# A change to a kernel

A Trainium2 kernel in Tile. Each change is traced through the code before it is run; then its result is given, and at the end why.

## The inputs

From the reference program:

~~~python
D_MODEL = 1024
BATCH = 1
SEQ = 512
DEPTH = 1
DEC_BATCH = 8
DEC_SEQ = 4
PAST_LEN = 2048
PAGE_SIZE = 128
RW_HEAD = 64
RW_HEADS = (D_MODEL // 2) // RW_HEAD
RW_WIDTH = RW_HEADS * RW_HEAD
W_LORA = 64
A_LORA = 64
G_LORA = 128
RW_GN_EPS = 64e-5
RW_SHIFT = 3 * RW_WIDTH + W_LORA + A_LORA + G_LORA
NSA_HEAD = 64
NSA_HEADS = (D_MODEL // 2) // NSA_HEAD
NSA_KV = 2
NSA_HPG = NSA_HEADS // NSA_KV
NSA_WIDTH = NSA_HEADS * NSA_HEAD
NSA_KV_COLS = NSA_KV * NSA_HEAD
NSA_SCALE = NSA_HEAD ** -0.5
CMP_STRIDE = 16
CMP_LEN = 2 * CMP_STRIDE
CMP_HID = 128
SEL_BLOCK = 64
SEL_TOPK = 16
WINDOW = 512
Q_BLOCK = 128
D_FF = 2816
N_IN = RW_SHIFT + NSA_WIDTH + 6 * NSA_KV_COLS + 3 * NSA_HEADS + 2 * D_MODEL
ALPHA = (2 * DEPTH) ** 0.25
BETA = (8 * DEPTH) ** -0.25
LN_EPS = 1e-5
NEG_INF = -1e30
BIG = 1e9
kernel_name = 'hybrid_rwkv7_nsa_macaron_deepnorm_step'
~~~

The reference program's inputs, by name, type and shape:

~~~text
x_prompt: float32 [1, 512, 1024]
x_sample: float32 [8, 4, 1024]
c_prompt: float32 [1, 1024]
c_sample: float32 [8, 1024]
cache_kv_cmp: float32 [1, 160, 128, 2, 2, 64]
cache_kv_sel: float32 [1, 160, 128, 2, 2, 64]
state_kv_win: float32 [1, 8, 512, 2, 2, 64]
state_wkv: float32 [1, 8, 8, 64, 64]
state_shift: float32 [1, 8, 1792]
page_table: int32 [8, 16]
w_ada: float32 [1, 1024, 9216]
b_ada: float32 [1, 9216]
ln_g: float32 [1, 3, 1024]
ln_b: float32 [1, 3, 1024]
ffn_w_gate: float32 [1, 2, 1024, 2816]
ffn_w_up: float32 [1, 2, 1024, 2816]
ffn_w_down: float32 [1, 2, 2816, 1024]
w_in: float32 [1, 1024, 5144]
b_in: float32 [1, 5144]
rw_mu: float32 [1, 1792]
rw_w0: float32 [1, 512]
rw_w2: float32 [1, 64, 512]
rw_a0: float32 [1, 512]
rw_a2: float32 [1, 64, 512]
rw_g2: float32 [1, 128, 512]
rw_k_k: float32 [1, 512]
rw_k_a: float32 [1, 512]
rw_r_k: float32 [1, 8, 64]
rw_ln_w: float32 [1, 512]
rw_ln_b: float32 [1, 512]
nsa_phi_pe: float32 [1, 2, 32, 64]
nsa_phi_w1: float32 [1, 2, 32, 64, 128]
nsa_phi_w2: float32 [1, 2, 128, 64]
w_out_a: float32 [1, 512, 1024]
w_out_b: float32 [1, 512, 1024]
w_o: float32 [1, 1024, 1024]
~~~

## The kernel

This version passes the check below. Parts that the changes do not touch are left out, as marked.

~~~python
import math
from contextlib import ExitStack
import numpy as np
import concourse.bass as bass
import concourse.tile as tile
from concourse import mybir
F32 = mybir.dt.float32
F32R = mybir.dt.float32r
I32 = mybir.dt.int32
AF = mybir.ActivationFunctionType
ALU = mybir.AluOpType
AX = mybir.AxisListType
PSUM = bass.MemoryType.PSUM
D = 1024
KT = D // 128
NP = 512
NB = 8
NT = 4
NS = NB * NT
TOK = NP + NS
# ... lines 21 to 45 left out
FF_PARTS = [(0, 8), (8, 15), (15, 22)]
def _constants():
    p = np.arange(128)
    c = {}
    c["ident"] = np.eye(128)
    c["ones_d"] = np.full((128, 128), 1.0 / D)
    same64 = (p[:, None] // 64) == (p[None, :] // 64)
    c["blk"] = same64 * 1.0
    c["blkm"] = same64 / 64.0
    incl = same64 & (p[:, None] <= p[None, :])
    strict = same64 & (p[:, None] < p[None, :])
    c["tri"] = np.concatenate([incl, strict], 1) * 1.0
    s = p % 64
    t = np.arange(64)
    c["mA"] = (s[:, None] < t[None, :]) * 1.0
    c["mE"] = (s[:, None] <= t[None, :]) * 1.0
    c["m16"] = ((s[:, None] // 16 == t[None, :] // 16) & (s[:, None] < t[None, :])) * 1.0
    sel = np.zeros((128, 15, 128))
    for k in range(15):
        sel[16 * (p // 16) + k, k, p] = 1.0
    c["sel16"] = sel.reshape(128, -1)
    t16 = np.arange(16)
    c["i16"] = (p[:, None] % 16 == t16[None, :]) * 1.0
    c["mX32"] = ((p[:, None] % 32) // 16 == np.arange(2)[None, :]) * 1.0
    t32 = np.arange(32)
    c["mW"] = ((p[:, None] % 32 >= 16) & (t32[None, :] < 16)) * 1.0
    c["i64"] = (s[:, None] == t[None, :]) * 1.0
    c["diag"] = np.where(p[None, :] <= p[:, None], 0.0, NEG)
    n = np.arange(32)
    ok = np.stack([(16 * n[None, :] + 31 <= 128 * qt + p[:, None]) & (n[None, :] < 31) for qt in range(4)], 1)
    c["cmask"] = np.where(ok, 0.0, NEG).reshape(128, -1)
    c["cvalid"] = (ok * 1.0).reshape(128, -1)
    q32 = p % 32
    sb = (q32[:, None] // 4 == t32[None, :] // 4)
    c["tri4"] = np.concatenate([sb & (q32[:, None] <= t32[None, :]), sb & (q32[:, None] < t32[None, :])], 1) * 1.0
# ... lines 81 to 87 stand in the diff
    rt = (p % 16) // 4
    new = []
    for r in range(2):
        m = (t32[None, :] // 4 == 4 * r + b4[:, None]) & (t32[None, :] % 4 <= rt[:, None])
        new.append(np.where(m, 0.0, NEG))
    c["newmask"] = np.concatenate(new, 1)
    c["winmask"] = np.where(np.arange(4)[None, :] > rt[:, None], 0.0, NEG)
    c["gsum"] = (p[:, None] // 4 == p[None, :] // 4) * 1.0
    rr = []
    for r in range(2):
        rr.append((q32[:, None] // 4 == 4 * r + b4[None, :]) & (q32[:, None] % 4 == rt[None, :]))
    c["grow"] = np.concatenate(rr, 1) * 1.0
    hd = (p % 32) // 16 * 4 + p % 4
    c["gparts"] = (q32[:, None] == np.arange(24)[None, :]) * 1.0
    c["hmask"] = np.repeat(hd[:, None] == np.arange(8)[None, :], 3, 1) * 1.0
    groups = {"g": ["ident"], "s": ["ones_d"],
              "a": ["diag", "cmask", "cvalid", "gparts"],
              "q": ["newmask", "winmask", "gsum", "grow", "hmask"],
              "r": ["tri", "blk", "tri4"],
              "t": ["mA", "mE", "m16", "sel16", "i16", "mX32", "mW", "i64", "mG4", "i32", "bmask", "blkm"]}
    offs, span, cols, o = {}, {}, [], 0
    for gname, names in groups.items():
        o0 = o
        for k in names:
            v = np.asarray(c[k], np.float32).reshape(128, -1)
            offs[k] = (gname, o - o0, o - o0 + v.shape[1])
            cols.append(v)
            o += v.shape[1]
        span[gname] = (o0, o)
    return np.ascontiguousarray(np.concatenate(cols, 1)), offs, span
CONSTS, COFF, CSPAN = _constants()
def build(tc, I, O, upto=99, dbg=None):
    nc = tc.nc
    V, S, T, G, SY = nc.vector, nc.scalar, nc.tensor, nc.gpsimd, nc.sync
    es = ExitStack()
# ... lines 123 to 142 left out
    def sm(shape=(128, 512), tag="sm"):
        return smp.tile([128, 512], F32, tag=tag, name=nm("sm"))
    def mm():
        return mmp.tile([128, 2, 512], F32, tag="mm", name=nm("mm"))
    def evict(out, in_):
        cnt["ev"] += 1
        if cnt["ev"] % 2:
            S.copy(out, in_)
        else:
            V.tensor_copy(out, in_)
    def mul(out, a, b):
        V.tensor_tensor(out, a, b, ALU.mult)
    def add(out, a, b):
        V.tensor_tensor(out, a, b, ALU.add)
    def sub(out, a, b):
        V.tensor_tensor(out, a, b, ALU.subtract)
    def stt(out, a, s, b, o0, o1):
        V.scalar_tensor_tensor(out, a, s, b, o0, o1)
    def ts(out, a, s1, s2, o0=ALU.mult, o1=ALU.add):
        V.tensor_scalar(out, a, s1, s2, o0, o1)
    def act(out, in_, f, bias=None, scale=1.0, accum_out=None):
# ... lines 164 to 168 left out
        S.activation(out, in_, f, scale=scale, **kw)
    def dump(name, ap):
        if dbg is not None and name in dbg:
# ... lines 172 to 181 left out
    def C(k):
        g_, a, b = COFF[k]
        return cgrp[g_][:, a:b]
# ... lines 185 to 208 left out
    def load_raw(src, eng=None):
        raw = wp.tile([128, wn], F32, tag="raw", name=nm("raw"), bufs=4)
        a, b = src.shape[1], src.shape[2]
        v = raw[:, :a * b].rearrange("p (a b) -> p a b", a=a)
        (eng or SY).dma_start(v, src)
        return v
    def split(raw, hl=None):
# ... lines 216 to 219 left out
        hi, lo = hl
        hv = hi[:, :a * b].rearrange("p (a b) -> p a b", a=a)
        lv = lo[:, :a * b].rearrange("p (a b) -> p a b", a=a)
        S.copy(hv, raw)
        sub(lv, raw, hv.bitcast(F32))
        return hv, lv
    def load_w(src, hl=None):
        return split(load_raw(src), hl)
    def wview(w, r0, r1, c0, c1):
        return w[r0:r1, c0:c1].rearrange("(k p) n -> p k n", p=128)
    def dense(ps, w, xs, nk, m=128, cut=272):
        hv, lv = w
        cols = [(0, 0, cut), (1, cut, TOK - cut)]
        for k in range(nk):
            xh, xl = xs(k)
            for j, (ww, xx) in enumerate(((hv, xh), (hv, xl), (lv, xh))):
# ... lines 236 to 238 left out
    def dense_half(pss, ws, xs, nk, c0, n):
        for k in range(nk):
            xh, xl = xs(k)
            for ps, (hv, lv) in zip(pss, ws):
                for j, (ww, xx) in enumerate(((hv, xh), (hv, xl), (lv, xh))):
# ... lines 244 to 259 left out
    def gather(b):
        raws[b] = []
        for c in range(4):
            graw = p0.tile([128, 1024], F32, tag="graw", name=nm("graw"), bufs=G_BUFS)
            ins = G.indirect_dma_start(out=graw, out_offset=None, in_=ctab,
# ... lines 265 to 272 left out
    for a in range(4):
        (SY if a % 2 else S).dma_start(pt[32 * a:32 * a + 32],
# ... lines 275 to 278 left out
    for a in range(4):
        G.iota(p31i[32 * a:32 * a + 32], [[0, 1]], base=a, channel_multiplier=4)
    V.tensor_scalar(p31i, p31i, 31, None, ALU.bitwise_and)
    V.tensor_scalar(idx, pt, 32, None, ALU.mult)
# ... lines 283 to 286 left out
    ident = C("ident")
    def c_prep(b, c):
# ... lines 289 to 293 left out
        ins = S.copy(xh[:, c], tr)
        cuts[b] = ins.ins
        (G if c in (C_POOL if b else C_POOL0) else V).tensor_tensor(xl[:, c], tr, xh[:, c].bitcast(F32), ALU.subtract)
# ... lines 297 to 305 left out
    G.memset(peT[:, 32:], 0.0)
    SY.dma_start(peT[:, 0:32], I["phi_pet"])
    pbs = sm()
    for v in range(2):
        for o in range(2):
            if v == 0:
                raw = load_raw(w1t[v, o])
            else:
                with tc.issue_after(halved):
                    raw = load_raw(w1t[v, o], S)
            cut = S.copy(w1h[:, v, o], raw).ins
            halved = cut if v == 0 else halved
            W1_ENG(V, G).tensor_tensor(w1l[:, v, o], raw, w1h[:, v, o].bitcast(F32), ALU.subtract)
            for jj in range(8):
                c, q = 16 * v + 8 * o + jj, 32 * (jj % 4)
                T.matmul(pbs[q:q + 32, 128 * v:128 * v + 128], peT[:, c:c + 32], raw[:, jj, :],
                         start=(o == 0 and jj < 4), stop=(o == 1 and jj > 3), tile_position=(0, q))
# ... lines 323 to 325 left out
    for v in range(2):
        T.matmul(pbs[:, 4 * v:4 * v + 4], pbr[:, 128 * v:128 * v + 128],
                 ident.rearrange("p (a b) -> p a b", a=4)[:, :, 0], start=True, stop=True)
    V.tensor_reduce(pebias, pbs[:, 0:8].rearrange("p (v a) -> p v a", v=2), AX.X, ALU.add)
    gather(1)
    def c_mm(b, v, jj):
# ... lines 332 to 336 left out
        for o in range(2):
            for j, (ww, xx) in enumerate(((w1h, xh), (w1l, xh), (w1h, xl))):
# ... lines 339 to 351 left out
    def c_out(b, ge, tile_=c_tile):
        ps = sm()
# ... lines 354 to 359 left out
        S.dma_start(kcd[:, :, b, :], kv.rearrange("p (v n) -> p v n", v=2))
# ... lines 361 to 377 left out
    V.tensor_copy(onesr, C("ones_d"))
# ... lines 379 to 383 left out
    def rows(dst, r, src, n):
        SY.dma_start(dst[r:r + n, :], src.rearrange("(r p) -> r p", p=128))
# ... lines 386 to 401 left out
    for h in range(2):
# ... lines 403 to 405 left out
        for j in range(7):
            T.transpose(tps[:, j * NB:(j + 1) * NB], sh_raw[:, j * 128:(j + 1) * 128], ident[:NB, :NB])
# ... lines 408 to 412 left out
    for k in range(KT):
        T.transpose(tps[:, k * 9:k * 9 + 9], sil[:, k * 128:(k + 1) * 128], ident[:9, :9])
# ... lines 415 to 417 left out
    T.transpose(tps[:, 0:120], rv0[0:120, :], ident[:120, :120])
    T.transpose(tps[:, 128:206], rv1[0:78, :], ident[:78, :78])
    V.tensor_copy(pv[:, 0:120], tps[:, 0:120])
    V.tensor_copy(pv[:, 128:206], tps[:, 128:206])
    ts(hpv[:, 0:4], pcol(A0, 4), 0.5, None, ALU.mult, ALU.bypass)
    ts(hpv[:, 4:8], pcol(KA_, 4), 0.5, None, ALU.mult, ALU.bypass)
    ts(hpv[:, 8:12], pcol(KA_, 4), -0.5, 1.0)
    ts(hmg, pcol(BMG, 16), 0.5, None, ALU.mult, ALU.bypass)
    ts(qb8, pcol(BQ, 4), 0.125, None, ALU.mult, ALU.bypass)
    w_ada = I["w_ada"][0]
    def ada(mods, pool_, tag):
        nq = 2 * len(mods)
        hold = {}
        def step(k):
# ... lines 432 to 434 left out
            for i, m in enumerate(mods):
                for h in range(2):
                    q = 2 * i + h
                    T.matmul(hold["ps"][32 * q:32 * q + 32, :], silT[:, k, :], raws_[i][:, h * 512:(h + 1) * 512],
                             start=(k == 0), stop=(k == KT - 1), tile_position=(0, 32 * q))
# ... lines 440 to 450 left out
        def finish():
            np_ = 32 * nq
            row = pool_.tile([128, D], F32, tag=tag, name=nm(tag), bufs=4)[:, 0:512]
            S.copy(row[:np_], hold["ps"][:np_])
            ps2 = sm()
            p2v = ps2.rearrange("p (c q n) -> p c q n", c=4, q=4)
            for c in range(4):
                T.transpose(p2v[:, c, 0:nq, :].rearrange("p q n -> p (q n)"), row[:np_, c * 128:(c + 1) * 128],
                            ident[:np_, :np_])
            for i, m in enumerate(mods):
                for h in range(2):
                    add(modT[:, m, 4 * h:4 * h + 4, :], p2v[:, :, 2 * i + h, 0:9],
                        pv[:, B_ADA + m * 8 + 4 * h:B_ADA + m * 8 + 4 * h + 4].unsqueeze(2).to_broadcast([128, 4, 9]))
# ... lines 464 to 466 left out
                if m in (2, 5, 8):
                    ts(mv, mv, 1.0, 0.5 / ALPHA, ALU.add, ALU.mult)
        return [lambda k=k: both(k) for k in range(KT + 1)] + [finish]
    def x_in(qt):
        m = 128 if qt < 4 else NS
        xr = wp.tile([128, D], F32, tag="raw", name=nm("raw"), bufs=4)
        src = I["x_prompt"][0, qt * 128:(qt + 1) * 128, :] if qt < 4 else I["x_sample"].rearrange("b t d -> (b t) d")
        SY.dma_start(xr[:m], src)
        for hf in range(2):
            tps = sm()
            for c in range(4):
                k = 4 * hf + c
                T.transpose(tps[:, c * 128:c * 128 + m], xr[:m, k * 128:(k + 1) * 128], ident[:m, :m])
# ... lines 480 to 482 left out
    def sel_rows():
        G.iota(p64i, [[0, 1]], base=0, channel_multiplier=1)
        with tc.issue_after(cuts[2]):
            for h in range(2):
                S.dma_start(pt8[64 * h:64 * h + 64].rearrange("p (c b) -> p c b", c=8),
                            bass.AP(ptab.tensor, NB * h, [[0, 64], [2 * NB, 8], [1, NB]]))
        with tc.issue_after(preps[5, 0]):
            V.tensor_scalar(p64i, p64i, 63, None, ALU.bitwise_and)
            V.tensor_scalar(idx8, pt8, 64, None, ALU.mult)
# ... lines 492 to 507 left out
    def mod_sample(out, x, sc, sh, k):
        V.tensor_tensor(bt(out), bt(x), modT[:, sc, k, 1:9].unsqueeze(2).to_broadcast([128, NB, NT]), ALU.mult)
        V.tensor_tensor(bt(out), bt(out), modT[:, sh, k, 1:9].unsqueeze(2).to_broadcast([128, NB, NT]), ALU.add)
    HT, NL = TOK // 2, TOK - 256
    def ln_prep(wk, k, h, run):
# ... lines 513 to 528 left out
        if k == KT - 2:
            res = []
            for tag, a in zip("zq", run):
                hi, lo = t_(tag + "h", F32R), t_(tag + "l", F32R)
                S.copy(hi, a)
                sub(lo, a, hi.bitcast(F32))
                res.append((hi, lo))
            return res
        return None
    def ln_sums(st, k, parts):
        for ps, xs_ in zip(st, parts or ()):
            for j, xx in enumerate(xs_):
                T.matmul(ps[:, 0:HT], onesr if len(xs_) == 2 else onesr.bitcast(F32), xx,
                         start=(k == KT - 2 and j == 0), stop=(k == KT - 1))
    def ln_scale(wk, st):
# ... lines 544 to 546 left out
        sub(rstd, q, rstd)
        act(rstd, rstd, AF.Sqrt, bias=eps_ln)
        V.reciprocal(rstd, rstd)
        mul(mr, m, rstd)
        return rstd, mr
    def layer_norm(wk, i, u, nsc, nsh):
        gs = wk.tile([128, KT, 2], F32, tag="gs", name=nm("gs"))
        mul(gs[:, :, 0], pcol(LNG + 8 * i, 8), modT[:, nsc, :, 0])
        mul(gs[:, :, 1], pcol(LNB + 8 * i, 8), modT[:, nsc, :, 0])
        add(gs[:, :, 1], gs[:, :, 1], modT[:, nsh, :, 0])
        def step(h, sc, k):
            rstd, mr = sc
            cs, m = slice(HT * h, HT * h + HT), HT - NS * h
            n = xT[:, k, cs]
            mul(n, n, rstd)
            if k < 2:
                sub(n, n, mr)
            else:
                G.tensor_tensor(n, n, mr, ALU.subtract)
# ... lines 566 to 570 left out
            S.copy(u[0][:, k, cs], uf)
            sub(u[1][:, k, cs], uf, u[0][:, k, cs].bitcast(F32))
# ... lines 573 to 576 left out
    class LayerNormOut:
        def __init__(self, wk, i):
            self.wk, self.t, self.i = wk, {}, i
            self.gb = [wk.tile([128, D], F32, name=f"lno{j}") for j in range(2)]
            for t, name in zip(self.gb, ("ln_g", "ln_b")):
                src = I[name][0, i]
                SY.dma_start(t, bass.AP(src.tensor, src.offset, [[0, 128], [1, D]]))
            fx = [yap.tile([128, 4 * TOK], dt, tag=f"yah{j}", name=f"lnx{j}") for j, dt in enumerate((F32R, F32))]
            self.rows, self.lhs = fx[0][:, 0:D], fx[0][:, D:D + NL]
# ... lines 586 to 635 left out
        def close(self):
# ... lines 637 to 641 left out
            for j, tag in enumerate("zq"):
                hi, lo = [lnp.tile([128, NL], F32R, tag=tag + c_, name=nm("lh")) for c_ in "hl"]
# ... lines 644 to 648 left out
            A, B, sg, lhs = slice(0, 64), slice(64, 128), self.sg, self.lhs
# ... lines 650 to 703 left out
    def last_product(load, xs, nk, gm, wk, between, final=None):
        ws, sc = [], []
# ... lines 706 to 732 left out
    def ffn(i, u, gm, wk, todo, early, mid, down_slots, between, lnw=None, final=None):
# ... lines 734 to 744 left out
        for f0, f1 in FF_PARTS:
# ... lines 746 to 758 left out
            for f in range(f0 + len(hs), f1):
                pg, pu = mm(), mm()
                ws = [load_w(src) for src in gate_up(i, f)]
# ... lines 762 to 834 left out
        ps = mm()
        dense(ps, w, usrc(u), KT, m=n, cut=256)
# ... lines 837 to 839 left out
        ps = proj(MG0 + s_ * D + n * 128)
        g_ = p_()
        hb = hmg[:, 8 * s_ + n:8 * s_ + n + 1]
        act(v256(g_), pr(ps), AF.Tanh, bias=hb, scale=0.5)
# ... lines 844 to 892 left out
        ps = proj(KV0 + j * 128)
# ... lines 894 to 897 left out
        act(v256(t), pr(ps), AF.Identity, bias=pcol(BKV + j))
# ... lines 899 to 929 left out
    def prompt_compress(v):
        x2 = ap_.tile([128, 1024], F32, tag="pp", name=nm("x2"), bufs=3)[:, 0:512]
        x2 = x2.rearrange("p (g n j) -> p g n j", g=2, n=32)
        for g in range(2):
            src = kvt[0, v][64 * g:64 * g + 64, 0:NP].rearrange("p (n j e) -> p n j e", n=32, e=2)
            for e in range(2):
                evict(x2[64 * e:64 * e + 64, g], src[:, :, :, e])
        ps = sm()
# ... lines 938 to 948 left out
        ps = sm()
# ... lines 950 to 968 left out
        ps = mm()
# ... lines 970 to 977 left out
        act(v256(gT), pr(ps), AF.Identity, bias=gb_)
# ... lines 979 to 993 left out
        ps = sm()
# ... lines 995 to 1001 left out
        st = ap_.tile([128, 2, 8], F32, tag="stc", name=nm("stc"), bufs=2)
# ... lines 1003 to 1020 left out
        ps = mm()
# ... lines 1022 to 1025 left out
        st = ap_.tile([128, 4], F32, tag="st", name=nm("st"), bufs=4)
# ... lines 1027 to 1035 left out
    def prompt_transposes(i, br, qt):
# ... lines 1037 to 1039 left out
        for g in range(2):
# ... lines 1041 to 1044 left out
            src = tps.rearrange("p (k q) -> p k q", k=4)[:, 0:qt + 1]
# ... lines 1046 to 1065 left out
        ps = proj(j * 128)
# ... lines 1067 to 1113 left out
    def samp_cmp(r):
        h = {}
        ps = sm()
        for b4 in range(4):
            T.matmul(ps[rows_of(b4), 0:128], qrows(4 * r + b4), kcv[r][0][:, b4, :], start=True, stop=True,
                     tile_position=(0, 32 * b4))
        st = sp.tile([128, 2], F32, tag="sts", name=nm("sts"), bufs=2)
# ... lines 1121 to 1129 left out
    def samp_cmp2(r, h):
        pc = h["pc"]
        ps = sm()
# ... lines 1133 to 1144 left out
        ts(h["smk"], sc[:, 0:NSEL], -1.0, NEG, ALU.not_equal, ALU.mult)
        tps = sm()
        T.transpose(tps[:, 0:128], pc[:, 1:129], ident)
# ... lines 1148 to 1157 left out
    def chunk_keys(raws_):
        kks = []
        for pr_ in range(2):
            tps = sm()
            for q in range(4):
                T.transpose(tps[:, q * 128:(q + 1) * 128], raws_[2 * pr_ + q // 2][:, q % 2, 0:128], ident)
# ... lines 1164 to 1167 left out
    def chunk_scores(r, br, c, h, kks):
# ... lines 1169 to 1171 left out
        if c is None:
            ps = sm()
            for b4 in range(4):
                T.matmul(ps[rows_of(b4), 0:32], qrows(4 * r + b4), ksn[:, br - 1, :], start=True, stop=True,
                         tile_position=(0, 32 * b4))
            add(e, ps[:, 0:32], C("newmask")[:, r * 32:(r + 1) * 32])
        else:
            ps = sm()
            for b4 in range(4):
                T.matmul(ps[rows_of(b4), 0:256], qrows(4 * r + b4), kks[b4 // 2][:, (b4 % 2) * 256:(b4 % 2) * 256 + 256],
                         start=True, stop=True, tile_position=(0, 32 * b4))
            if br == 1:
                V.tensor_tensor(e.rearrange("p (j k q) -> p j k q", j=2, q=32),
                                ps[:, 0:256].rearrange("p (j k q) -> p j k q", j=2, q=32),
                                h["smk"][:, 4 * c:4 * c + 4].unsqueeze(1).unsqueeze(3).to_broadcast([128, 2, 4, 32]),
                                ALU.add)
            else:
                S.copy(e, ps[:, 0:256])
                if c == 0:
                    ev = e.rearrange("p (j q) -> p j q", j=2)[:, :, 0:2]
                    add(ev, ev, C("winmask").rearrange("p (q j) -> p j q", j=2))
        st = sp.tile([128, 4], F32, tag="sto", name=nm("sto"), bufs=6)
# ... lines 1194 to 1198 left out
        if s_["m"] is not None:
            stt(s_["l"], s_["l"], st[:, 2:3], st[:, 1:2], ALU.mult, ALU.add)
# ... lines 1201 to 1203 left out
    def chunk_weights(c, e):
        tps = sm()
        pT = sp.tile([128, 256], F32, tag="spT", name=nm("spT"), bufs=2)
        if c is None:
            T.transpose(tps[:32, 0:128], e, ident)
            evict(pT[:32, 0:128], tps[:32, 0:128])
        else:
            for j in range(2):
                T.transpose(tps[:, j * 128:(j + 1) * 128], e[:, j * 128:(j + 1) * 128], ident)
            evict(pT, tps[:, 0:256])
        return pT
    def chunk_values(r, br, c, h, raws_, st, first_, pT):
# ... lines 1216 to 1226 left out
        else:
            stt(s_["acc"], s_["acc"], st[:, 2:3], acc[:, 0:128], ALU.mult, ALU.add)
    def samp_out(r, h):
        ps = sm()
        T.matmul(ps[:, 0:24], C("grow")[0:32, r * 128:(r + 1) * 128], gts, start=True, stop=True)
        gm = sp.tile([128, 24], F32, tag="gm", name=nm("gm"))
        mul(gm, ps[:, 0:24], C("hmask"))
# ... lines 1234 to 1236 left out
        ts(yr, yr, gr_[:, 0:1], None, ALU.mult, ALU.bypass)
        for br in (1, 2):
            s_ = h[br]
            V.reciprocal(s_["l"], s_["l"])
            mul(gr_[:, br:br + 1], gr_[:, br:br + 1], s_["l"])
            stt(yr, s_["acc"], gr_[:, br:br + 1], yr, ALU.mult, ALU.add)
        tps = sm()
        T.transpose(tps[:, 0:128], yr, ident)
# ... lines 1245 to 1249 left out
    def sample_steps():
# ... lines 1251 to 1258 left out
        for n, un in enumerate(units):
# ... lines 1260 to 1267 left out
            yield
# ... lines 1269 to 1271 left out
            yield
        chunk_values(*pend)
        for r in range(2):
            samp_out(r, hr[r])
            yield
# ... lines 1277 to 1320 left out
    for n, _ in enumerate(prompt_steps()):
# ... lines 1322 to 1331 left out
    for i in range(4):
        S.copy(ybh[0][:, i, :], yb[:, i, :])
        sub(ybh[1][:, i, :], yb[:, i, :], ybh[0][:, i, :].bitcast(F32))
# ... lines 1335 to 1341 left out
    SY.dma_start(w2e[64:65, :], I["rw_w0"][0].unsqueeze(0))
# ... lines 1343 to 1346 left out
    G.memset(tw[64:65, :], 1.0)
# ... lines 1348 to 1356 left out
    def rt(shape, tag, bufs=1, dt=F32):
        return (rp if tag in ("e", "sraw", "sig", "ar", "wce", "s0T") else rq).tile(list(shape), dt, tag=tag, name=nm(tag), bufs=bufs)
    def ee():
        return rt([128, TOK], "e", NE)
    gate_tile[0] = ee
    def ff(shape):
        return rt(shape, "f", NF)
# ... lines 1364 to 1369 left out
    def bc(ap, shape):
        return ap.to_broadcast(list(shape))
    def head_sums(mat, src):
        ps = mm()
        for h in range(2):
            T.matmul(ps[:, h, 0:272], mat, src[:, 272 * h:272 * h + 272], start=True, stop=True)
        return ps
    def rw_front(ht, d):
        hs = slice(ht * 128, (ht + 1) * 128)
        xr, xk, xv = ee(), ee(), ee()
        for t, j in ((xk, 4 + ht), (xr, ht), (xv, 8 + ht)):
            SY.dma_start(t, xdr[j])
        sraw = rt([64, NB, 2, 64], "sraw", 2)
# ... lines 1383 to 1386 left out
        sig = rt([128, 5, 128], "sig")
        ps = mm()
# ... lines 1389 to 1396 left out
        yield
        ta = ee()
        ps = mm()
        for h in range(2):
            R = slice(64 - 64 * h, 128 - 64 * h)
            T.matmul(ps[:, h, 0:272], a2t[R, hs], xwa[R, 272 * h:272 * h + 272], start=True, stop=True)
        act(v272(ta), halves(ps), AF.Tanh, bias=hpv[:, ht:ht + 1], scale=0.5)
        sq = ee()
        act(sq, xk, AF.Square, scale=pcol(KK_ + ht))
        yield
        ps = head_sums(C("blk"), sq)
# ... lines 1408 to 1411 left out
        stt(kk, xk, pcol(KK_ + ht), y0, ALU.mult, ALU.mult)
        yield
        wm1, wc, wi = ee(), ee(), ee()
        for tb in range(2):
            ps = sm()
            for t2 in range(2):
                T.matmul(ps[:, t2 * 256:(t2 + 1) * 256], sig[:, 2 * tb + t2, :], C("tri"), start=True, stop=True)
# ... lines 1419 to 1421 left out
        ps = sm()
        T.matmul(ps[:, 0:64], sig[0:32, 4, :], C("tri4")[0:32, :], start=True, stop=True)
        for dst, e, sgn in ((wm1, 1, -CDEC), (wc, 0, -CDEC), (wi, 0, CDEC)):
            act(dst[:, NP:], ps[:, 32 * e:32 * e + 32], AF.Exp, scale=sgn)
        yield
        km = ee()
        ts(km, ta, hpv[:, 4 + ht:5 + ht], hpv[:, 8 + ht:9 + ht])
        G.tensor_tensor(km, km, xk, ALU.mult)
        mul(rn, rn, sq)
        ts(rn, rn, -0.5, 1.5)
        mul(kk, kk, rn)
        ts(ta, ta, 0.5, 0.5)
        yield
        be, ka = ee(), ee()
        ar = rt([128, 2, TOK], "ar", 2)
        mul(ar[:, 0, :], wm1, kk)
        mul(be, kk, ta)
        mul(be, be, wi)
        mul(ar[:, 1, :], wc, xr)
        mul(ka, km, wi)
        rk = ee()
        G.tensor_tensor(rk, xr, km, ALU.mult)
        yield
        wce = rt([128, 16], "wce", 2)
# ... lines 1446 to 1448 left out
        for b in range(NB):
            T.transpose(tps[:, b * 64:(b + 1) * 64], sraw[:, b].rearrange("p h j -> p (h j)"), ident[:64, :64])
        s0T = rt([128, NB, 64], "s0T", 3)
        S.copy(s0T, tps.rearrange("p (b i) -> p b i", b=NB))
        d.update(ar=ar, be=be, ka=ka, xv=xv, wce=wce, s0T=s0T, rk=rk)
        yield
    def rw_prompt(ht, d):
        ar, be, ka, xv, wce, y = (d[k] for k in ("ar", "be", "ka", "xv", "wce", "y"))
        mA, mE = C("mA"), C("mE")
        sel = C("sel16").rearrange("p (k q) -> p k q", k=15)
        av = rt([128, 4, 2, 2, 64], "av")
        bE = rt([128, 4, 2, 2, 64], "bE", 2)
        kt_ = ff([128, 4, 2, 64])
        vt = ff([128, 4, 2, 64])
        at = ff([128, 4, 2, 64])
        btm = ff([128, 4, 2, 64])
        ft = ff([128, 4, 2, 64])
        def products(lhs, o1_, o2_):
            pss = [sm() for _ in range(2)]
            for cp in range(4):
                for c2 in range(2):
                    c0 = cp * 128 + c2 * 64
                    for h in range(2):
                        H = slice(64 * h, 64 * h + 64)
                        T.matmul(pss[h][64 * c2:64 * c2 + 64, cp * 128:(cp + 1) * 128], lhs[H, c0:c0 + 64],
                                 ar[H, :, c0:c0 + 64], start=True, stop=True)
            for h in range(2):
                pvw = pss[h].rearrange("p (c e t) -> p c e t", c=4, e=2)
                mul(o1_[:, :, h, :], pvw[:, :, 0, :], bc(mA.unsqueeze(1), [128, 4, 64]))
                mul(o2_[:, :, h, :], pvw[:, :, 1, :], bc(mE.unsqueeze(1), [128, 4, 64]))
        def by_token(src, dst):
            tps = sm()
            for cp in range(4):
                T.transpose(tps[:, cp * 128:(cp + 1) * 128], src[:, cp * 128:(cp + 1) * 128], ident)
            S.copy(dst, tps.rearrange("p (c h j) -> p c h j", c=4, h=2))
        products(be, at, bE[:, :, :, 1, :])
        at8 = at.rearrange("p c h t -> p (c h) t")
        d16 = ff([128, 8, 64])
        mul(d16, at8, bc(C("m16").unsqueeze(1), [128, 8, 64]))
        dd = rt([128, 8, 16], "dd")
        V.tensor_reduce(dd, d16.rearrange("p q (b t) -> p q t b", b=4), AX.X, ALU.add)
        x16 = rt([128, 8, 16], "x16", 2)
        V.tensor_copy(x16, bc(C("i16").unsqueeze(1), [128, 8, 16]))
        tmp = rt([128, 8, 16], "t16", 2)
        yield
        products(ka, btm, ft)
        for k4 in range(4):
# ... lines 1496 to 1500 left out
            for k_ in range(nk):
# ... lines 1502 to 1504 left out
                mul(tmp[:, :, 0:n], ab, bc(x16[:, :, k:k + 1], [128, 8, n]))
                sub(x16[:, :, k + 1:], x16[:, :, k + 1:], tmp[:, :, 0:n])
            if k4 < 3:
                by_token(*((ar[:, 0, :], av[:, :, :, 0, :]), (be, bE[:, :, :, 0, :]), (xv, vt))[k4])
            yield
        x32 = rt([128, 8, 2, 16], "x32", 2)
        mul(x32, bc(x16.unsqueeze(2), [128, 8, 2, 16]),
            bc(C("mX32").unsqueeze(1).unsqueeze(3), [128, 8, 2, 16]))
        x32f = x32.rearrange("p q b t -> p q (b t)")
        t32 = rt([128, 8, 32], "t32", 2)
        V.transpose(t32.rearrange("p q t -> p (q t)"), x32f.rearrange("p q t -> p (q t)"))
        ps = sm()
        for q in range(8):
            cp, h = q // 2, q % 2
            for c2 in range(2):
                P = slice(64 * c2, 64 * c2 + 64)
                T.matmul(ps[P, q * 64:q * 64 + 64], btm[P, cp, h, :], vt[P, cp, h, :], start=True, stop=True)
        S.copy(av[:, :, :, 1, :], ps.rearrange("p (c h i) -> p c h i", c=4, h=2))
        yield
        w1 = rt([128, 8, 32], "w1", 2)
        ps = sm()
        for pg in range(4):
            R = slice(32 * pg, 32 * pg + 32)
            o = 32 * (pg % 2)
            for q in range(8):
                T.matmul(ps[R, q * 32:q * 32 + 32], at8[R, q, o:o + 32], t32[R, q, :], start=True, stop=True,
                         tile_position=(32 * pg, 32 * pg))
        mul(w1, ps[:, 0:256].rearrange("p (q t) -> p q t", q=8), bc(C("mW").unsqueeze(1), [128, 8, 32]))
        yield True
        ps = sm()
        for pg in range(4):
            R = slice(32 * pg, 32 * pg + 32)
            for q in range(8):
                T.matmul(ps[R, q * 32:q * 32 + 32], w1[R, q, :], x32f[R, q, :], start=True, stop=True,
                         tile_position=(32 * pg, 32 * pg))
        sub(x32f, x32f, ps[:, 0:256].rearrange("p (q t) -> p q t", q=8))
        t32b = rt([128, 8, 32], "t32", 2)
        V.transpose(t32b.rearrange("p q t -> p (q t)"), x32f.rearrange("p q t -> p (q t)"))
        x64 = ff([128, 8, 64])
        for c2 in range(2):
            a, b = 64 * c2, 64 * c2 + 32
            G.memset(x64[b:b + 32, :, 0:32], 0.0)
            G.tensor_copy(x64[a:a + 32, :, 0:32], x32f[a:a + 32])
            G.tensor_copy(x64[b:b + 32, :, 32:64], x32f[b:b + 32])
        by_token(ka, kt_)
        yield True
        w21 = rt([128, 8, 32], "w1", 2)
        ps = sm()
        for c2 in range(2):
            a, b = 64 * c2, 64 * c2 + 32
            for q in range(8):
                T.matmul(ps[b:b + 32, q * 32:q * 32 + 32], at8[a:a + 32, q, 32:64], t32b[a:a + 32, q, :],
                         start=True, stop=True, tile_position=(a, b))
            evict(w21[b:b + 32], ps[b:b + 32, 0:256].rearrange("p (q t) -> p q t", q=8))
        yield True
        ps = sm()
        for c2 in range(2):
            a, b = 64 * c2, 64 * c2 + 32
            for q in range(8):
                T.matmul(ps[a:a + 32, q * 32:q * 32 + 32], w21[b:b + 32, q, :], x32f[b:b + 32, q, :],
                         start=True, stop=True, tile_position=(b, a))
            act(x64[a:a + 32, :, 32:64], ps[a:a + 32, 0:256].rearrange("p (q t) -> p q t", q=8), AF.Copy, scale=-1.0)
        yield
        u1 = ff([128, 8, 64])
        u2 = ff([128, 8, 64])
        ps = mm()
        for q in range(8):
            cp, h = q // 2, q % 2
            for c2 in range(2):
                P = slice(64 * c2, 64 * c2 + 64)
# ... lines 1575 to 1579 left out
        yield
        im = ff([128, 4, 2, 64])
        rh = ff([128, 4, 2, 64])
        ps = mm()
        for cp in range(4):
            for h in range(2):
                for c2 in range(2):
                    P = slice(64 * c2, 64 * c2 + 64)
# ... lines 1588 to 1590 left out
        arv = ar[:, 1, 0:NP].rearrange("p (c s t) -> p c s t", c=4, s=2)
        for c2 in range(2):
            sub(im[:, :, c2, :], bc(C("i64").unsqueeze(1), [128, 4, 64]), pvw[:, c2, :, 0, :])
            sub(rh[:, :, c2, :], arv[:, :, c2, :], pvw[:, c2, :, 1, :])
        yield
        nd = ff([128, 4, 2, 64])
        wcv = wce[:, 0:8].rearrange("p (c s) -> p c s", s=2)
        ps = mm()
        for cp in range(4):
            for h in range(2):
                for c2 in range(2):
                    P = slice(64 * c2, 64 * c2 + 64)
# ... lines 1603 to 1605 left out
        for c2 in range(2):
            mul(nd[:, :, c2, :], ps[:, c2, 0:256].rearrange("p (c i) -> p c i", c=4),
                bc(wcv[:, :, c2:c2 + 1], [128, 4, 64]))
        yield
# ... lines 1610 to 1612 left out
        sst = ff([128, 8, 64])
        V.tensor_copy(sst[:, 0, :], ndf[:, 0, :])
        pso = mm()
        for c in range(1, 8):
            ps = sm()
            for h in range(2):
                H = slice(64 * h, 64 * h + 64)
                T.matmul(ps[H, 0:64], imf[H, c, :], sst[H, c - 1, :], start=True, stop=True)
            stt(sst[:, c, :], ps[:, 0:64], wce[:, c:c + 1], ndf[:, c, :], ALU.mult, ALU.add)
            if c < 5:
                cp = c - 1
                for h in range(2):
                    for c2 in range(2):
                        P = slice(64 * c2, 64 * c2 + 64)
                        o = pso[64 * h:64 * h + 64, c2, cp * 64:(cp + 1) * 64]
                        T.matmul(o, vt[P, cp, h, :], ft[P, cp, h, :], start=True, stop=False)
                        T.matmul(o, u2[P, 2 * cp + h, :], bE[P, cp, h, 1, :], start=False, stop=True)
            if c == 5:
                S.copy(y[:, 0:NP].rearrange("p (c s t) -> p s c t", c=4, s=2),
                       pso[:, :, 0:256].rearrange("p s (c t) -> p s c t", c=4))
            yield
        ps = sm()
        for c in range(1, 8):
            for h in range(2):
                H = slice(64 * h, 64 * h + 64)
                T.matmul(ps[H, c * 64:(c + 1) * 64], sst[H, c - 1, :], rhf[H, c, :], start=True, stop=True)
        add(y[:, 64:NP], y[:, 64:NP], ps[:, 64:])
        yield
        tps = sm()
        T.transpose(tps[:64, 0:128], sst[:, 7, :], ident)
        so = rt([64, 2, 64], "so")
        V.tensor_copy(so, tps[:64, 0:128].rearrange("p (h j) -> p h j", h=2))
        SY.dma_start(O["new_wkv_prompt"][0, 0, 2 * ht:2 * ht + 2].rearrange("h i j -> i h j"), so)
    def rw_sample(ht, d):
# ... lines 1647 to 1719 stand in the diff
        sos = rt([64, NB, 2, 64], "sraw", 2)
        for hb in range(2):
            tps = sm()
            for b in range(4):
                T.transpose(tps[:64, b * 128:(b + 1) * 128], s0T[:, 4 * hb + b, :], ident)
            S.copy(sos[:, 4 * hb:4 * hb + 4], tps[:64].rearrange("p (b h j) -> p b h j", b=4, h=2))
        for h in range(2):
            SY.dma_start(O["new_wkv_sample"][0, :, 2 * ht + h].rearrange("b i j -> i b j"), sos[:, :, h])
        yield
        bon = ee()
        brk = rt([128, 128], "brk")
        ts(brk, C("blk"), pcol(RK_ + ht), None, ALU.mult, ALU.bypass)
        ps = head_sums(brk, d["rk"])
        mul(v272(bon), halves(ps), v272(xv))
        yield
        ps = head_sums(g2t[:, ht * 128:(ht + 1) * 128], sgd)
        gw = ee()
        act(v272(gw), halves(ps), AF.Identity, scale=pcol(GNW + ht))
        stt(v272(bon), v272(bon), pcol(GNB + ht), halves(ps), ALU.add, ALU.mult)
        d.update(bon=bon, gw=gw)
    def rw_tail(ht, d):
        y, gw, bon = d["y"], d["gw"], d["bon"]
        ps = head_sums(C("blkm"), y)
        sub(v272(y), v272(y), halves(ps))
        sq = ee()
        act(sq, y, AF.Square)
        mul(gw, gw, y)
        yield
        ps = head_sums(C("blkm"), sq)
        rs, r2 = ee(), sq
        act(v272(rs), halves(ps), AF.Abs_reciprocal_sqrt, bias=eps_gn)
        act(r2, rs, AF.Square)
        stt(v272(r2), halves(ps), eps_gn, v272(r2), ALU.add, ALU.mult)
        mul(gw, gw, rs)
        ts(r2, r2, -0.5, 1.5)
        mul(gw, gw, r2)
        yield
        add(gw, gw, bon)
        S.copy(yah[0][:, ht, :], gw)
        sub(yah[1][:, ht, :], gw, yah[0][:, ht, :].bitcast(F32))
        yield
    def rw_head(ht):
        d = {}
        yield from rw_front(ht, d)
# ... lines 1764 to 1766 left out
        while live:
# ... lines 1768 to 1774 left out
            yield small
        yield from rw_tail(ht, d)
    def wob_steps():
        for n in range(KT):
            if n in (2, 3):
                for j4 in (2 * n - 4, 2 * n - 3):
                    m = min(4, RW_TILES - 4 * j4)
                    tps = sm()
                    for j in range(m):
                        T.transpose(tps[:9, j * 128:(j + 1) * 128], lastc[:, 4 * j4 + j, :], ident)
                    so = ff([9, 512])
                    S.copy(so[:, 0:m * 128], tps[:9, 0:m * 128])
                    cols = slice(512 * j4, 512 * j4 + m * 128)
# ... lines 1788 to 1793 left out
            g_ = rt([128, TOK], "gst", 2)
            SY.dma_start(g_, gdr[1, n])
            w = split(raw)
            for h in range(2):
                cs = slice(HT * h, HT * h + HT)
                ps = sm()
                dense_half([ps], [w], lambda k: (ybh[0][:, k, :], ybh[1][:, k, :]), 4, HT * h, HT)
                stt(g_[:, cs], g_[:, cs], 1.0, ps[:, 0:HT], ALU.add, ALU.mult)
                if h == 0:
                    yield
            mbd[n] = dp.tile([128, TOK], F32, name=f"mbd{n}")
            G.dma_start(mbd[n], g_)
            yield
# ... lines 1807 to 1839 left out
    def merge_part(ps, w, k0, k1):
        hv, lv = w
        for k in range(k0, k1):
            for j, (ww, xx) in enumerate(((hv, yah[0]), (hv, yah[1]), (lv, yah[0]))):
# ... lines 1844 to 1871 left out
    for n in range(KT):
# ... lines 1873 to 1879 left out
        stt(v272(ga), v272(u[0][:, n, :].bitcast(F32)), 1.0, halves(ps), ALU.add, ALU.mult)
        add(ga, ga, u[1][:, n, :].bitcast(F32))
        S.copy(u[0][:, n, :], ga)
        sub(u[1][:, n, :], ga, u[0][:, n, :].bitcast(F32))
        G.tensor_copy(xT[:, n, 0:1], ga[:, 0:1])
# ... lines 1885 to 1903 left out
    early = [[load_w(src, sl.pop(0)) for src in gate_up(1, f)] for f in range(2)]
# ... lines 1905 to 1933 left out
def laid_out(inputs):
    a = {name: np.asarray(inputs[name]) for name in _INS}
# ... lines 1936 to 1942 left out
    return {name: np.ascontiguousarray(v) for name, v in a.items()}
# ... lines 1944 to 1959 left out
~~~

## The check

Each version is built for the chip and then run in the instruction-level simulator with its race detector on. The run must end, and the outputs must be finite and agree with the reference within bounds. A version can fail by a data race, a semaphore race, a deadlock, NaN or inf, wrong values, a read of memory that it has not written, or a refusal by the build. The simulator fills memory that was never written with NaN and refuses most reads of bytes that still belong to an earlier tile. Tile gives a tile its slot at its first write; tiles of one tag take their slots in the order in which the code first writes them, while other ready work may be reordered; a deadlock over slots is found when the kernel is built.

## Change 1, to the kernel above

~~~diff
--- before.py
+++ after.py
@@ -81,7 +81,7 @@
     st = sb & (q32[:, None] < t32[None, :])
     ic = sb & (q32[:, None] <= t32[None, :])
     lo = sb & (q32[:, None] > t32[None, :])
-    c["mG4"] = np.concatenate([st, ic, st, ic, lo], 1) * 1.0
+    c["mG4"] = np.concatenate([st, ic, lo], 1) * 1.0
     c["i32"] = (q32[:, None] == t32[None, :]) * 1.0
     c["bmask"] = (q32[:, None] // 4 == np.arange(8)[None, :]) * 1.0
     b4 = p // 32
@@ -1647,73 +1647,68 @@
         bm = C("bmask")
         ar, be, ka, xv, wce, y, s0T = (d[k] for k in ("ar", "be", "ka", "xv", "wce", "y", "s0T"))
         HF = [slice(64 * h, 64 * h + 64) for h in range(2)]
-        HT_ = [slice(32 * h, 32 * h + 32) for h in range(2)]
-        def by_head(out, lhs, rhs, ko, mo, start=True, stop=True):
+        R = [[slice(64 * h + 32 * a, 64 * h + 32 * a + 32) for h in range(2)] for a in range(2)]
+        def by_head(out, lhs, rhs, start=True, stop=True):
             for h in range(2):
-                T.matmul(out(h), lhs(h), rhs(h), start=start, stop=stop, tile_position=(ko * h, mo * h))
-        ps = sm()
-        for j, src in enumerate((ar[:, 0, NP:], be[:, NP:], ka[:, NP:], xv[:, NP:])):
-            by_head(lambda h: ps[HT_[h], j * 64:(j + 1) * 64], lambda h: src[HF[h]],
-                    lambda h: ident[HF[h], HF[h]], 64, 32)
-        tk = rt([64, 4, 64], "tk")
-        S.copy(tk, ps[:64, 0:256].rearrange("p (a j) -> p a j", a=4))
-        ps = sm()
-        by_head(lambda h: ps[HT_[h], 0:64], lambda h: be[HF[h], NP:], lambda h: ar[HF[h], :, NP:], 64, 32)
-        by_head(lambda h: ps[HT_[h], 64:128], lambda h: ka[HF[h], NP:], lambda h: ar[HF[h], :, NP:], 64, 32)
-        by_head(lambda h: ps[HT_[h], 128:160], lambda h: ar[HF[h], 0, NP:], lambda h: be[HF[h], NP:], 64, 32)
-        gg = rt([64, 5, 32], "gg")
-        mul(gg.rearrange("p a t -> p (a t)"), ps[:64, 0:160], C("mG4")[0:64])
-        ia = rt([64, 32], "ia")
-        sub(ia, C("i32")[0:64], gg[:, 0, :])
-        yield
-        ps = sm()
-        by_head(lambda h: ps[HT_[h], 0:32], lambda h: gg[HT_[h], 0, :], lambda h: gg[HT_[h], 4, :], 32, 32)
-        by_head(lambda h: ps[HT_[h], 32:96], lambda h: gg[HT_[h], 2, :], lambda h: tk[HT_[h], 3, :], 32, 32)
-        abv = rt([64, 96], "abv")
-        V.tensor_copy(abv, ps[:64, 0:96])
-        yield
-        ps = sm()
-        by_head(lambda h: ps[HT_[h], 0:32], lambda h: abv[HT_[h], 0:32], lambda h: ia[HT_[h], :], 32, 32)
-        add(ia, ia, ps[:64, 0:32])
-        yield
-        ps = sm()
-        by_head(lambda h: ps[HF[h], 0:32], lambda h: tk[HT_[h], 0, :], lambda h: ia[HT_[h], :], 32, 64)
-        by_head(lambda h: ps[HT_[h], 64:128], lambda h: ia[HT_[h], :], lambda h: abv[HT_[h], 32:96], 32, 32)
+                T.matmul(out(h), lhs(h), rhs(h), start=start, stop=stop,
+                         tile_position=(lhs(h).start_partition(), out(h).start_partition()))
+        def each(f, out, *in_):
+            for h in range(2):
+                f(out[R[0][h]], *(x[R[0][h]] for x in in_))
+        ps = sm()
+        for w, a, src in ((0, 0, be), (0, 1, ka), (1, 0, ar[:, 0, :]), (1, 1, xv)):
+            by_head(lambda h: ps[R[a][h], w * 64:(w + 1) * 64], lambda h: src[HF[h], NP:], lambda h: ident[HF[h], HF[h]])
+        tk = rt([128, 2, 64], "tk")
+        S.copy(tk, ps[:, 0:128].rearrange("p (w j) -> p w j", w=2))
+        ps = sm()
+        for a, src in ((0, be), (1, ka)):
+            by_head(lambda h: ps[R[a][h], 0:64], lambda h: src[HF[h], NP:], lambda h: ar[HF[h], :, NP:])
+            by_head(lambda h: ps[R[a][h], 64:96], lambda h: ar[HF[h], 0, NP:], lambda h: src[HF[h], NP:])
+        gg = rt([128, 96], "gg")
+        mul(gg, ps[:, 0:96], C("mG4"))
+        ia = rt([128, 32], "ia")
+        sub(ia, C("i32"), gg[:, 0:32])
+        yield
+        ps = sm()
+        by_head(lambda h: ps[R[0][h], 0:32], lambda h: gg[R[0][h], 0:32], lambda h: gg[R[0][h], 64:96])
+        ps2 = sm()
+        by_head(lambda h: ps2[R[0][h], 0:64], lambda h: gg[R[1][h], 0:32], lambda h: tk[R[1][h], 1, :])
+        abv = rt([128, 96], "abv")
+        each(V.tensor_copy, abv[:, 0:32], ps[:, 0:32])
+        each(S.copy, abv[:, 32:96], ps2[:, 0:64])
+        yield
+        ps = sm()
+        by_head(lambda h: ps[R[0][h], 0:32], lambda h: abv[R[0][h], 0:32], lambda h: ia[R[0][h], :])
+        each(add, ia, ia, ps[:, 0:32])
+        yield
+        ps = sm()
+        by_head(lambda h: ps[HF[h], 0:32], lambda h: tk[R[0][h], 1, :], lambda h: ia[R[0][h], :])
+        by_head(lambda h: ps[R[0][h], 64:128], lambda h: ia[R[0][h], :], lambda h: abv[R[0][h], 32:96])
         u1T = rt([128, 32], "u1T")
         V.tensor_copy(u1T, ps[:, 0:32])
-        u2s = rt([64, 64], "u2s")
-        V.tensor_copy(u2s, ps[:64, 64:128])
+        u2s = rt([128, 64], "u2s")
+        each(V.tensor_copy, u2s, ps[:, 64:128])
         yield
         ps = sm()
         for w, lhs in enumerate((u1T, ar[:, 1, NP:])):
-            for h in range(2):
-                o = 64 * w + 32 * h
-                T.matmul(ps[o:o + 32, :], lhs[HF[h]], s0T[HF[h]].rearrange("p b i -> p (b i)"), start=True, stop=True,
-                         tile_position=(64 * h, o))
+            by_head(lambda h: ps[R[w][h], :], lambda h: lhs[HF[h]], lambda h: s0T[HF[h]].rearrange("p b i -> p (b i)"))
         wide = rt([128, NB, 64], "wide", 2)
         mul(wide, ps.rearrange("p (b i) -> p b i", b=NB), bc(bm.unsqueeze(2), [128, NB, 64]))
         sas = rt([128, 64], "sas")
         V.tensor_reduce(sas, wide.rearrange("p b i -> p i b"), AX.X, ALU.add)
-        stt(sas[:64], sas[:64], -1.0, u2s, ALU.mult, ALU.subtract)
-        yield
-        ps = sm()
-        by_head(lambda h: ps[HF[h], 0:32], lambda h: sas[HT_[h]], lambda h: gg[HT_[h], 1, :], 32, 64, stop=False)
-        by_head(lambda h: ps[HF[h], 0:32], lambda h: tk[HT_[h], 3, :], lambda h: gg[HT_[h], 3, :], 32, 64, start=False)
+        each(lambda o, a, b: stt(o, a, -1.0, b, ALU.mult, ALU.subtract), tk[:, 1, :], sas, u2s)
+        yield
+        ps = sm()
+        by_head(lambda h: ps[HF[h], 0:32], lambda h: tk[HF[h], 1, :], lambda h: gg[HF[h], 32:64])
         ps2 = sm()
-        for h in range(2):
-            R = slice(64 + 32 * h, 96 + 32 * h)
-            T.matmul(ps2[HF[h], 0:32], sas[R], C("i32")[R], start=True, stop=True, tile_position=(64 + 32 * h, 64 * h))
+        by_head(lambda h: ps2[HF[h], 0:32], lambda h: sas[R[1][h]], lambda h: C("i32")[R[1][h]])
         S.copy(y[:, NP:], ps[:, 0:32])
         add(y[:, NP:], y[:, NP:], ps2[:, 0:32])
         yield
-        wsa = rt([64, NB, 64], "wide", 2)
-        wsv = rt([64, NB, 64], "wide", 2)
-        G.tensor_tensor(wsa, bc(sas[:64].unsqueeze(1), [64, NB, 64]), bc(bm[:64].unsqueeze(2), [64, NB, 64]), ALU.mult)
-        G.tensor_tensor(wsv, bc(tk[:, 3].unsqueeze(1), [64, NB, 64]), bc(bm[:64].unsqueeze(2), [64, NB, 64]), ALU.mult)
-        ps = sm()
-        for a, w_ in ((1, wsa), (2, wsv)):
-            by_head(lambda h: ps[HF[h], :], lambda h: tk[HT_[h], a, :],
-                    lambda h: w_[HT_[h]].rearrange("p b i -> p (b i)"), 32, 64, start=(a == 1), stop=(a == 2))
+        ws = rt([128, NB, 64], "wide", 2)
+        G.tensor_tensor(ws, bc(tk[:, 1].unsqueeze(1), [128, NB, 64]), bc(bm.unsqueeze(2), [128, NB, 64]), ALU.mult)
+        ps = sm()
+        by_head(lambda h: ps[HF[h], :], lambda h: tk[HF[h], 0, :], lambda h: ws[HF[h]].rearrange("p b i -> p (b i)"))
         add(s0T, s0T, ps.rearrange("p (b i) -> p b i", b=NB))
         G.tensor_tensor(s0T, s0T, bc(wce[:, 8:16].unsqueeze(2), [128, NB, 64]), ALU.mult)
         yield
~~~

### Trace

1. The hunks in order.
- Hunk 1: `mG4` shrinks from 160 to 96 columns, `[st, ic, lo]`; later offsets in group "t" come from `COFF`.
- Hunk 2a: `HT_` gives way to `R[a][h]`; `by_head` takes `tile_position` from `start_partition()`; new helper `each`.
- Hunk 2b: `tk` becomes [128,2,64], `gg` [128,96], `ia` [128,32], `abv` [128,96], `u2s` [128,64]; a new `ps2` from `sm()`.
- Hunk 2c: the `stt` now writes `tk[:, 1, :]`; the two accumulation pairs become single K=64 matmuls; `wsa`/`wsv` merge into `ws`, tag "wide".

2. Partitions. `R[0]` = 0:32 and 64:96, `R[1]` = 32:64 and 96:128. Each head's 64 rows hold group 0, then group 1. The masks depend on `q32 = p % 32`, so all four quadrants see the same mask. Every start is 0, 32, 64 or 96, and the tile position equals the operands' starts, as the Trainium skill, TensorE: Matmul & The Clock Gate, requires. `start_partition()` is printed nowhere else; its definition is not among the printed lines.

3. The `tk` matmuls. Each has lhs `src[HF[h], NP:]` (K=64, M=32) and rhs `ident[HF[h], HF[h]]`, 64 columns.
- (w=0,a=0) be: quadrants 0 and 2, columns 0:64.
- (0,1) ka: quadrants 1 and 3, columns 0:64.
- (1,0) ar0: quadrants 0 and 2, columns 64:128.
- (1,1) xv: quadrants 1 and 3, columns 64:128.
All of `ps[:, 0:128]` is written before `S.copy(tk, ...)`. Do two row tiles meet in a bank quadrant? Row 0 (h=0) writes quadrants 0 and 1, row 64 writes 2 and 3. They are disjoint. Result: `tk[:,0]` = be on R0, ka on R1; `tk[:,1]` = ar0 on R0, xv on R1.

4. The `gg` matmuls. a=0 gives be·ar on R0 columns 0:64 and ar0·be on 64:96. a=1 gives ka·ar on R1 columns 0:64 and ar0·ka on 64:96. `ps[:, 0:96]` is fully written, and `C("mG4")` is [128,96]. Mapping: old `gg[:,0]`, `[:,1]`, `[:,4]` are R0 columns 0:32, 32:64, 64:96 with st, ic, lo. Old `[:,2]`, `[:,3]` are R1 columns 0:32, 32:64 with st, ic. Rows again pair h=0 with quadrants 0,1 and h=1 with 2,3. All are `start=True, stop=True`, so cleared bits cost no partial sum. `sub(ia, ...)` writes all 128 rows from written `gg`.

5. The `abv` stage. The first product has rows 0 and 64 into quadrants 0 and 2 of `ps`. The second has lhs `gg[R[1][h], 0:32]`, rows 32 and 96, output on R0. In `ps` it would put row tile 32 beside row tile 0 in quadrant 0, which the Trainium skill, PSUM — Partial Sum Buffer, counts as a collision. `ps2 = sm()` is a second live tile, so another bank. Lhs and rhs `tk[R[1][h], 1, :]` (xv) share their start. It equals old `gg[:,2]` times `tk[:,3]`. `each` copies only R0 rows: VectorE reads `ps`, ScalarE reads `ps2`. `abv` R1 rows stay unwritten; every later read is `abv[R[0][h], ...]`. `y` already used two `sm()` tiles together, so the slot peak in this function stays two.

6. `each(add, ia, ia, ps[:, 0:32])` reads `ps` on R0 only, exactly what the matmul wrote. One input is PSUM, one SBUF, same start partition: legal.

7. `u1T` and `u2s`. First `by_head`: lhs `tk[R[0][h], 1, :]` = ar0 (old `tk[:,0]`), K=32, M=64, output `HF[h]`, columns 0:32. Second: output R0, columns 64:128. Quadrant 0 gets row 0 twice, quadrant 2 gets row 64 twice; no mixed rows. `ps[:, 0:32]` is written on 128 partitions for `u1T`. `u2s` is written on R0 only.

8. `sas`. For w=0 lhs `u1T[HF[h]]` goes to `R[0][h]`, for w=1 `ar[:, 1, NP:]` goes to `R[1][h]`; 512 columns, one bank. Four quadrants are covered, row 0 into 0,1 and row 64 into 2,3. `wide` and `sas` are full. The `stt` runs on R0: `tk[R0,1] = -sas - u2s`. Both SBUF inputs start at 0, then both at 64, so no mixed-quadrant inputs arise. `u2s` is read only where written. Does overwriting ar0 in `tk` lose a reader? Its only reader is the step 7 matmul, earlier in program order; Tile tracks that write-after-read, and the data chain `u1T` → `sas` orders it as well. xv on R1 is untouched.

9. `y`. Old: sasᵀ·gg1 + xvᵀ·gg3 in two K=32 matmuls. New: lhs `tk[HF[h], 1, :]` stacks new sas (32 rows) over xv (32 rows); rhs `gg[HF[h], 32:64]` stacks gg1 over gg3. The K=64 contraction is the same sum. M=64, output `HF[h]`. `ps2` takes `sas[R[1][h]]`, the ar1 term of head h, which the `stt` does not touch; old rows 64+32h held the same term. Rows 32 and 96 go to quadrants 0,1 and 2,3 of their own tile. `C("i32")[R[1][h]]` is the identity by `q32`.

10. State update. `ws[p,b,i] = tk[p,1,i] * bm[p,b]` on 128 partitions: GpSimd, SBUF operands only, both starting at 0. Each core reads its own partitions, written by ScalarE and VectorE, under Tile's waits. The matmul: lhs `tk[HF[h], 0, :]` stacks be over ka, rhs stacks masked sas over masked xv. Old pairs were (`tk[:,1]`=be, `wsa`) and (`tk[:,2]`=ka, `wsv`), so the sum matches. Tag "wide" has 2 slots and now two tiles per call instead of three; the last reader of `wide` is the `tensor_reduce`.

11. Removed work carries no hand-written waits; the removed `start=False` matmuls leave no open group. The count of `yield`s in the hunk is seven before and after. Bytes per partition: `tk` 1024 → 512, `gg` 640 → 384, the rest unchanged; `mG4` drops 256 bytes. Any other use of `mG4`, `tk` or `gg` would lie in left-out lines; none is printed.

12. Weighing. No printed line reads unwritten memory, mixes row tiles in one bank quadrant, or changes the algebra. The riskiest new access is the row-32/96 matmul onto R0, closed by `ps2 = sm()`; next is the in-place write to `tk[:, 1, :]`, closed by the chain of step 8. The remaining uncertainty is the builder's handling of `start_partition()`. The forecast is a pass.

Verdict before the run: it passes the check (chance of passing: 85 in 100).

### Result

The version passed the check. It also gave the right result on a Trainium2 chip.

## Why change 1 passed

A near version failed with a data race:

~~~text
PsumBankConflict: PSUM bank conflict (core 0): PE WRITE(sm_1495_11285) and the earlier PE WRITE(sm_1495_11285) both use PSUM bank 4, partitions 0-31, and nothing orders them: the earlier instruction is PE instruction #7178 and engine PE is only synchronized with PE instructions through #7167. PSUM collision: two Tensor Engine matmuls from different row tiles (stationary operands at SBUF partitions 0 and 32, tiling mode 32x32) write the same PSUM bank quadrant (partitions 0-31 and 0-31) without ordering. The PE array runs different row tiles of one tiling mode concurrently; on trn2 this is NRT error 1004 (PSUM_COLLISION) at 4 or more fp32 columns per matmul and silently wrong sums at 1-2 colu [cut]
~~~

From that version to this one:

~~~diff
--- before.py
+++ after.py
@@ -1672,7 +1672,9 @@
         ps = sm()
         by_head(lambda h: ps[R[0][h], 0:32], lambda h: gg[R[0][h], 0:32], lambda h: gg[R[0][h], 64:96])
-        by_head(lambda h: ps[R[0][h], 32:96], lambda h: gg[R[1][h], 0:32], lambda h: tk[R[1][h], 1, :])
+        ps2 = sm()
+        by_head(lambda h: ps2[R[0][h], 0:64], lambda h: gg[R[1][h], 0:32], lambda h: tk[R[1][h], 1, :])
         abv = rt([128, 96], "abv")
-        each(V.tensor_copy, abv, ps[:, 0:96])
+        each(V.tensor_copy, abv[:, 0:32], ps[:, 0:32])
+        each(S.copy, abv[:, 32:96], ps2[:, 0:64])
         yield
         ps = sm()
~~~

The tightest place is the `abv` stage. The change puts ka and xv on the `R[1]` rows, so the product with stationary `gg[R[1][h], 0:32]` runs from partitions 32 and 96, but its output lands on `R[0][h]`, partitions 0:32 and 64:96. The product before it, stationary `gg[R[0][h], 0:32]`, runs from partitions 0 and 64 into those same quadrants.

The deciding rule comes from the Trainium skill, PSUM — Partial Sum Buffer: two TensorE writes from different row tiles of one tiling mode must not meet unordered in one bank quadrant, because row tiles run concurrently. The message states the same rule.

The near version wrote both products into one tile, `ps[R[0][h], 0:32]` and `ps[R[0][h], 32:96]`. Its message names two PE writes to `sm_1495_11285`, bank 4, partitions 0-31, stationary operands at partitions 0 and 32: likely the h=0 matmul of each of those two lines. Disjoint columns gave no protection.

Here `ps2 = sm()` gives the second product a second live tile, hence its own bank. Inside `ps2`, row 32 writes partitions 0:32 and row 96 writes 64:96, so the quadrants differ. The evacuation is split to match: `V.tensor_copy` reads `ps`, `S.copy` reads `ps2`, each on `R[0]` rows, the ones written.

The trace in hindsight. Step 5 decided it: it saw that row tile 32 would sit beside row tile 0 in quadrant 0 of `ps`, and closed that with `ps2 = sm()`, the very fault of the near version's message. Step 2 rested on `start_partition()`, whose definition is not printed, and step 11 on left-out lines for other uses of `mG4`, `tk` and `gg`. The build, the simulator pass and the right result on the chip settle both doubts, and also show that the slots behind `sm()`, whose number is left out, are enough.

To carry over. When a change moves matmul operands to other 32-row groups, list for each PSUM tile the stationary start partition and the output quadrant of every matmul. Two different row tiles of one tiling mode must not write one quadrant of a bank unordered, even at disjoint columns; separate PSUM tiles cure that.
